# A change to a kernel

A Trainium2 kernel in Tile. Each change is traced through the code before it is run; then its result is given, and at the end why.

## The inputs

From the reference program:

~~~python
D_MODEL = 1024
BATCH = 1
SEQ = 1024
DEPTH = 1
DEC_BATCH = 8
DEC_SEQ = 1
PAST_LEN = 8192
PAGE_SIZE = 128
D_A = D_MODEL
CHUNK = 128
GW_A = 128
G_A = D_A // GW_A
D_B = D_MODEL
H_B = 16
BW_B = D_B // H_B
CONV_W = 4
C_RG = 8.0
EPS = 1e-6
SPLIT_SIZES = (D_A, D_A, D_A, D_B, D_B, D_MODEL, D_MODEL)
SPLIT_IDX = tuple(int(s) for s in np.cumsum(SPLIT_SIZES)[:-1])
D_IN = int(sum(SPLIT_SIZES))
kernel_name = "hybrid_gmlp_rglru_decoder_step"
_drawn_inputs = setup_inputs
def setup_inputs(seed: int = 0) -> dict:
    key = jax.random.key(seed)
    ks = jax.random.split(key, 24)
    f32 = jnp.float32
    n = lambda k, shape, s: jax.random.normal(k, shape, f32) * s
    a0 = jax.random.uniform(ks[19], (DEPTH, D_B), f32, 0.9, 0.999)
    p = a0 ** (1.0 / C_RG)
    lam = jnp.log(p) - jnp.log1p(-p)
    return {
        "x_prompt": n(ks[0], (BATCH, SEQ, D_MODEL), 1.0),
        "x_sample": n(ks[1], (DEC_BATCH, DEC_SEQ, D_MODEL), 1.0),
        "c_prompt": n(ks[2], (BATCH, D_MODEL), 1.0),
        "c_sample": n(ks[3], (DEC_BATCH, D_MODEL), 1.0),
        "state_rglru_h": n(ks[4], (DEPTH, DEC_BATCH, D_B), 0.5),
        "state_conv": n(ks[5], (DEPTH, DEC_BATCH, CONV_W - 1, D_B), 1.0),
        "w_ada": n(ks[6], (DEPTH, D_MODEL, 3 * D_MODEL), 0.5 * D_MODEL ** -0.5),
        "b_ada": n(ks[7], (DEPTH, 3 * D_MODEL), 0.01),
        "norm_g": 1.0 + n(ks[8], (DEPTH, D_MODEL), 0.05),
        "w_in": n(ks[9], (DEPTH, D_MODEL, D_IN), D_MODEL ** -0.5),
        "v_norm_g": 1.0 + n(ks[10], (DEPTH, D_A), 0.05),
        "w_s": n(ks[11], (DEPTH, G_A, CHUNK, CHUNK), CHUNK ** -0.5),
        "b_s": 1.0 + n(ks[12], (DEPTH, G_A, CHUNK), 0.1),
        "conv_w": n(ks[13], (DEPTH, CONV_W, D_B), CONV_W ** -0.5),
        "conv_b": n(ks[14], (DEPTH, D_B), 0.01),
        "w_rg_a": n(ks[15], (DEPTH, H_B, BW_B, BW_B), BW_B ** -0.5),
        "b_rg_a": n(ks[16], (DEPTH, D_B), 0.01),
        "w_rg_x": n(ks[17], (DEPTH, H_B, BW_B, BW_B), BW_B ** -0.5),
        "b_rg_x": n(ks[18], (DEPTH, D_B), 0.01),
        "lam": lam,
        "w_pa": n(ks[20], (DEPTH, D_A, D_MODEL), D_A ** -0.5),
        "w_pb": n(ks[21], (DEPTH, D_B, D_MODEL), D_B ** -0.5),
        "w_out": n(ks[22], (DEPTH, D_MODEL, D_MODEL), D_MODEL ** -0.5),
        "final_g": 1.0 + n(ks[23], (D_MODEL,), 0.05),
    }
def setup_inputs(seed=0):
    import zlib
    import numpy as np
    out = dict(_drawn_inputs(seed))
    spreads = {}
    factors = {'b_s': 4.782, 'b_rg_a': 31.678, 'b_rg_x': 8.0}
    for name, (base, spread) in spreads.items():
        noise = np.random.default_rng([zlib.crc32(name.encode()), seed]).standard_normal(out[name].shape)
        drawn = base * np.exp(spread * noise) if base else spread * noise
        out[name] = __import__('jax').numpy.asarray(drawn.astype(out[name].dtype))
    for name, factor in factors.items():
        out[name] = (out[name] * factor).astype(out[name].dtype)
    return out
~~~

## The kernel

This version passes the check below. Parts that the changes do not touch are left out, as marked.

~~~python
from contextlib import ExitStack
import concourse.bass as bass
import concourse.tile as tile
from concourse import mybir
from concourse.masks import make_identity
from concourse._compat import with_exitstack
F32 = mybir.dt.float32
F32R = mybir.dt.float32r
AF = mybir.ActivationFunctionType
ALU = mybir.AluOpType
P = 128
D = 1024
KT = D // P
NP = 1024
NS = 8
T = NP + NS
NT = NP // P
CH = T // 3
QW = T // 4
QP = NP // 4
HT = T // 2
HD = 512
NF = 2
EPS = 1e-6
C_RG = 8.0
NSLOT = 36
O_U, O_V, O_GA, O_XB, O_GB, O_ZA, O_ZB = (i * D for i in range(7))
V_SH, V_SC, V_NG, V_CB, V_BE, V_BO, V_LAM, V_CW, V_END = 0, 8, 16, 24, 32, 40, 48, 56, 88
class InOrder:
    def __init__(self, tc, eng, on):
        self.tc, self.eng, self.on = tc, eng, on
    def __getattr__(self, name):
        f = getattr(self.eng, name)
        def call(*args, **kwargs):
            ins = f(*args, **kwargs)
            if self.on[0]:
                self.last = self.tc.keep_in_program_order(ins).ins
            return ins
        return call
# ... lines 40 to 74 left out
):
    nc = tc.nc
    in_order = [False]
    V, A, TE = (InOrder(tc, e, in_order) for e in (nc.vector, nc.scalar, nc.tensor))
    G, S = (InOrder(tc, e, in_order) for e in (nc.gpsimd, nc.sync))
    const = ctx.enter_context(tc.tile_pool(name="const", bufs=1))
    slots = ctx.enter_context(tc.tile_pool(name="slots", bufs=NSLOT))
    sml = ctx.enter_context(tc.tile_pool(name="sml", bufs=2))
    psp = [None]
    drm = ctx.enter_context(tc.tile_pool(name="drm", bufs=1, space=bass.MemoryType.DRAM))
    win = w_in[0]
    wada = w_ada[0]
    def ctile(shape, name, dt=F32):
        return const.tile(shape, dt, tag=name, name=name)
    def slot(name, shape=None, dt=F32):
        t = slots.tile([P, T], dt, tag="s", name=name)
        if shape is None:
            return t[:, 0:T]
        n = 1
        for d in shape[1:]:
            n *= d
        v = t[:, 0:n]
        if len(shape) == 3:
            v = v.rearrange("p (a b) -> p a b", a=shape[1])
        elif len(shape) == 4:
            v = v.rearrange("p (a b c) -> p a b c", a=shape[1], b=shape[2])
        return v
    def bank(name):
        if pairs_of_banks[0]:
            return pair_bank(name)[:, 0, :]
        return psp[0].tile([P, HD], F32, tag="ps", name=name)
    def pair_bank(name):
        return psp[0].tile([P, 2, HD], F32, tag="pp", name=name)
# ... lines 108 to 110 left out
    aux, wst = [None], [None]
    def new_phase(bufs=8):
        phase.close()
        pairs_of_banks[0] = bufs == 4
        psp[0] = phase.enter_context(
            tc.tile_pool(
                name="psp", bufs=bufs, space=bass.MemoryType.PSUM, reuse_waits="tile"
            )
        )
        for pool, name in ((wst, "wst"), (aux, "aux")):
            pool[0] = phase.enter_context(tc.tile_pool(name=name, bufs=4, reuse_waits="tile"))
    new_phase()
    def half_tile(name):
        return aux[0].tile([P, HT], F32, tag="fk", name=name, bufs=5 if pairs_of_banks[0] else 3)
    def tok8(tt):
        return tt // 2 * QW + tt % 2 * P
    def tok(tt):
        return (tt % 4) // 2 * QW + tt % 2 * P
    def split(hi, lo, src, eng=None):
        A.activation(hi, src, AF.Copy)
        (eng or V).tensor_tensor(lo, src, hi.bitcast(F32), ALU.subtract)
    last_w = [None]
    def load_raw(name, shape, parts):
        raw = wst[0].tile(shape, F32, tag="raw", name=f"raw_{name}", bufs=4)
        for dst, src in parts(raw):
            last_w[0] = S.dma_start(out=dst, in_=src).ins
        return raw
    def load_split(name, shape, parts):
        raw = load_raw(name, shape, parts)
        hi = wst[0].tile(shape, F32R, tag="wf", name=f"hi_{name}", bufs=4)
        lo = wst[0].tile(shape, F32R, tag="wf", name=f"lo_{name}", bufs=4)
        split(hi[:], lo[:], raw[:])
        return hi, lo
    def load_w(name, w2d, col):
        return load_split(
            name,
            [P, KT, P],
            lambda r: [(r[:], w2d[:, col : col + P].rearrange("(k p) n -> p k n", p=P))],
        )
# ... lines 150 to 168 left out
    def warm(n):
        for _ in range(n):
            TE.matmul(wup[:, 0:P], ident, ident, start=True, stop=True)
    pre_act = ctile([P, 2], "pre_act")
    A.activation(pre_act, nhalf, AF.Silu)
    def inv_rms(name, ss, rows, n, rs=None):
        ms = sml.tile([P, 8], F32, tag="ms", name=f"ms_{name}", bufs=4)
        if rs is None:
            rs = sml.tile([P, 8], F32, tag="rs", name=f"rs_{name}", bufs=4)
        V.tensor_scalar(ms[:rows, :n], ss, 1.0 / D, EPS, ALU.mult, ALU.add)
        G.tensor_tensor(
            rs[:rows, :n], ms[:rows, :n], nhalf[:rows, 0:1].broadcast_to([rows, n]), ALU.pow
        )
        return rs[:rows, :n]
    crow = sml.tile([72, P], F32, tag="rows", name="crow", bufs=4)
    nc.sync.dma_start(out=crow[0:64, :], in_=c_sample.rearrange("b (k p) -> (b k) p", p=P))
    nc.sync.dma_start(out=crow[64:72, :], in_=c_prompt.rearrange("b (k p) -> (b k) p", p=P))
    def ada_parts(kt, half):
        rows = wada[half * HD : (half + 1) * HD]
        return lambda r: [
            (
                r[:, :, j * P : (j + 1) * P],
                rows[:, j * D + kt * P : j * D + (kt + 1) * P].rearrange("(k p) n -> p k n", p=P),
            )
            for j in range(2)
        ]
    def ada_raw(kt):
        out = []
        for q in range(2):
            if kt < 8:
                raw = slot(f"raw_ada{kt}_{q}", [P, 4, 2 * P])
            else:
                raw = wst[0].tile([P, 4, 2 * P], F32, tag="raw", name=f"raw_ada{kt}_{q}", bufs=4)
            for dst, src in ada_parts(kt, q)(raw):
                last_w[0] = nc.sync.dma_start(out=dst, in_=src).ins
            out.append(raw)
        return out
    adas = {}
    def ada_hi(kt, q):
        hi = wst[0].tile([P, 4, 2 * P], F32R, tag="wf", name=f"hi_ada{kt}_{q}", bufs=4)
        A.activation(hi[:], adar[kt][q][:], AF.Copy)
        adas[kt, q] = [hi]
    def ada_lo(kt, q):
        lo = wst[0].tile([P, 4, 2 * P], F32R, tag="wf", name=f"lo_ada{kt}_{q}", bufs=4)
        V.tensor_tensor(lo[:], adar[kt][q][:], adas[kt, q][0][:].bitcast(F32), ALU.subtract)
        adas[kt, q].append(lo)
    def ada_split(kt, q):
        ada_hi(kt, q)
        ada_lo(kt, q)
# ... lines 218 to 230 left out
    def x_src(tt):
        return x_prompt[0, tt * P : (tt + 1) * P, :] if tt < NT else x_sample[:, 0, :]
    xts = {}
    def x_load(tt):
        if tt in (6, 7):
            xt = aux[0].tile([P, D], F32, tag="x", name=f"x{tt}", bufs=2)
        else:
            xt = slot(f"x{tt}", [P, D])[0 : P if tt < NT else NS]
        xts[tt] = xt
        if tt in (6, 7):
            with tc.issue_after(last_w[0]):
                last_w[0] = nc.sync.dma_start(out=xt, in_=x_src(tt)).ins
        else:
            last_w[0] = nc.sync.dma_start(out=xt, in_=x_src(tt)).ins
    xrs = {}
    def x_sq(tt):
        rows = P if tt < NT else NS
        ss = xrs[tt] = sml.tile([P, 1], F32, tag="ssx", name=f"ssx{tt}", bufs=4)[:rows]
        A.activation(junk[:rows], xts[tt], AF.Square, accum_out=ss)
    def x_ms(tt):
        xrs[tt] = inv_rms(f"x{tt}", xrs[tt], P if tt < NT else NS, 1)
    def x_rms(tt):
        x_sq(tt)
        x_ms(tt)
    def x_scale(tt, eng):
        eng.tensor_scalar(xts[tt], xts[tt], xrs[tt], None, ALU.mult)
    vec = ctile([P, V_END], "vec")
    def vec_load(eng, parts):
        a = parts[0][0]
        e = parts[-1][0] + parts[-1][1].shape[0] // P
        vrow = sml.tile([e - a, P], F32, tag="rows", name=f"vrow{a}", bufs=4)
# ... lines 262 to 282 left out
    def vec_fin(vrow, a, e):
        ps = bank(f"vec{a}")
        TE.transpose(ps[:, 0 : e - a], vrow, ident[0 : e - a, 0 : e - a])
        A.activation(vec[:, a:e], ps[:, 0 : e - a], AF.Copy)
# ... lines 287 to 290 left out
    def wv_raw(kt):
        raw = wvr[kt] = wst[0].tile([P, 2, HD], F32, tag="raw", name=f"raw_wv{kt}", bufs=4)
        for half in range(2):
            c0 = O_V + half * HD
            last_w[0] = nc.sync.dma_start(
                out=raw[:, half], in_=win[kt * P : (kt + 1) * P, c0 : c0 + HD]
            ).ins
# ... lines 298 to 320 left out
    def ada_full(kt, q):
        if q == 0:
            adaps[kt] = bank(f"ada{kt}")
        for k in range(4):
            TE.matmul(
                adaps[kt][0:9, 0 : 2 * P],
                scf[:, 4 * q + k, 0:9],
                adar[kt][q][:, k, :],
                start=(q == 0 and k == 0),
                stop=(q == 1 and k == 3),
            )
    ats = {}
    def ada_at(kt):
        ps = adaps[kt]
        at = ats[kt] = sml.tile([9, 2, P], F32, tag="at", name=f"at{kt}", bufs=1)
        atv = at[:].rearrange("p j n -> p (j n)")
        if kt < NF:
            A.activation(atv, ps[0:9, 0 : 2 * P], AF.Copy)
        else:
            A.activation(atv, ps[32:41, 0 : 2 * P], AF.Copy)
            V.tensor_tensor(atv, ps[0:9, 0 : 2 * P], atv, ALU.add)
    def ada_ss(kt):
        ps, at = adaps[kt], ats[kt]
# ... lines 344 to 356 left out
    def make_ht(kt, t0, n):
        ps = bank(f"ht{kt}_{t0}")
        for j in range(n):
            TE.transpose(ps[:, j * P : (j + 1) * P], xts[t0 + j][:, kt * P : (kt + 1) * P], ident)
        return ps, kt, t0, n
    def h_tile(kt, half):
        if (kt, half) not in h:
            h[kt, half] = slots.tile([P, 2, HT], F32R, tag="s", name=f"h{kt}_{half}")
        return h[kt, half]
    def runs(t0, n):
        if n == 4 and t0 % 4 == 0:
            return [(0, n)]
        out, a = [], t0
        while a < t0 + n:
            b = min(t0 + n, a // 2 * 2 + 2)
            out.append((a - t0, b - a))
            a = b
        return out
    def put_h(ps, kt, t0, n, mid=None, *args):
        a8, s8 = av[:, kt, 8:9], sv[:, kt, 8:9]
        hf = sml.tile([P, HD], F32, tag="hf", name=f"hf{kt}_{t0}", bufs=1)[:, 0 : n * P]
# ... lines 378 to 397 left out
    def make_h(kt, t0, n):
        put_h(*make_ht(kt, t0, n))
# ... lines 400 to 426 left out
    def wv_hi(kt, half):
        t = slot(f"wv{kt}_{half}", [P, 2, HD], F32R)
        wv[kt, half] = (t[:, 0], t[:, 1])
        return t[:, 0], wvr[kt][:, half]
    def wv_lo(kt, half):
        hi, lo = wv[kt, half]
        V.tensor_tensor(lo, wvr[kt][:, half], hi.bitcast(F32), ALU.subtract)
    def wv_split(kt, half):
        A.activation(*wv_hi(kt, half), AF.Copy)
        wv_lo(kt, half)
    def tok_mm(ps, xhl, whl, k, rows, c0, sl, passes=(0, 1, 2)):
        xh, xl = xhl
        wh, wl = whl
        for j in passes:
            a, b = ((xh, wh), (xh, wl), (xl, wh))[j]
            TE.matmul(
                ps[0:rows, 0 : sl.stop - sl.start],
                a[:, c0 : c0 + rows],
                b[:, sl],
                start=(k == 0 and j == 0),
                stop=(k == KT - 1 and j == 2),
            )
    def packed_mm(ps, pk, whl, k, sl):
        for j, b in enumerate(whl):
            TE.matmul(
                ps[0:41, 0 : sl.stop - sl.start],
                pk[:, k, 0:41],
                b[:, sl],
                start=(k == 0 and j == 0),
                stop=(k == KT - 1 and j == 1),
            )
    def unpack(dst, ps, n):
        A.activation(dst, ps[32 : 32 + n, :], AF.Copy)
        V.tensor_tensor(dst, ps[0:n, :], dst, ALU.add)
    h0s = slice(0, HD)
    vps = {}
    def v_mm(kt, tts, half):
        for tt in tts:
            if (tt, half) not in vps:
                vps[tt, half] = bank(f"v{tt}_{half}")
        for j in range(3):
            for tt in tts:
                ht = h[kt, tt // 4]
                hx = (ht[:, 0], ht[:, 1])
                tok_mm(vps[tt, half], hx, wv[kt, half], kt, P, tok(tt), h0s, (j,))
# ... lines 472 to 580 left out
    vd = drm.tile([NP, D], F32, tag="vd", name="vd")
    def v_evac(tt, half, ps, late=False):
        st = half_tile(f"vst{tt}_{half}")[:, 0:HD]
        with tc.high_priority(offset=400 if late else 0):
            V.tensor_copy(st, ps)
            A.activation(junk[:, 0:HD], ps, AF.Square, accum_out=ssv[:, tt, half : half + 1])
        nc.sync.dma_start(out=vd[tt * P : (tt + 1) * P, half * HD : (half + 1) * HD], in_=st)
    vsr = slot("vsr", [P, D])[0:NS]
    def v_tile(tt, half):
        ps = bank(f"v{tt}_{half}")
        for k in range(KT):
            if tt < NT:
                ht = h[k, tt // 4]
                tok_mm(ps, (ht[:, 0], ht[:, 1]), wv[k, half], k, P, tok(tt), h0s)
            else:
                packed_mm(ps, hsp, wv[k, half], k, h0s)
        if tt < NT:
            v_evac(tt, half, ps, True)
        else:
            unpack(vsr[:, half * HD : (half + 1) * HD], ps, NS)
    def ht3(k0):
        ps = bank(f"ht3_{k0}")
        for j in range(4):
            c0 = (k0 + j) * P
            TE.transpose(ps[:, j * P : (j + 1) * P], xts[3][:, c0 : c0 + P], ident)
        for j in range(4):
            put_h(ps[:, j * P : (j + 1) * P], k0 + j, 3, 1)
# ... lines 608 to 640 left out
    def softplus():
# ... lines 642 to 656 left out
        V.tensor_scalar(crg, l3, C_RG, None, ALU.mult)
        V.tensor_scalar(ncrg, l3, -C_RG, None, ALU.mult)
    softplus()
    for tt in (6, 7):
# ... lines 661 to 664 left out
    def spatial_consts():
        ones1 = sml.tile([9, 2, P], F32, tag="at", name="ones1", bufs=1)[0:1, 0]
        G.memset(ones1, 1.0)
        vgr = sml.tile([KT, P], F32, tag="rows", name="vgr", bufs=4)
        w0r = sml.tile([1, KT], F32, tag="w0r", name="w0r", bufs=1)
# ... lines 670 to 689 left out
    HF = {}
    def x_forms(kp):
        a11, a21 = h[kp, 0], h[kp, 1]
        a12, a22 = h[kp + 4, 0], h[kp + 4, 1]
        f1 = slots.tile([P, 2, HT], F32, tag="s", name=f"f1_{kp}")
        f2 = slots.tile([P, 2, HT], F32, tag="s", name=f"f2_{kp}")
        f3 = slots.tile([P, 2, HT], F32, tag="s", name=f"f3_{kp}")
# ... lines 697 to 700 left out
        def form(name, src):
            t = slots.tile([P, 2, HT], F32R, tag="s", name=f"{name}_{kp}")
            split(t[:, 0], t[:, 1], src)
            HF[name, kp] = t
        V.tensor_tensor(f3[:, 0], f1[:, 1], f2[:, 1], ALU.add)
        form("S1", f3[:, 0])
        V.tensor_tensor(f3[:, 1], f3[:, 0], f1[:, 0], ALU.subtract)
        form("S2", f3[:, 1])
        HF["A11", kp], HF["A12", kp], HF["A22", kp] = a11, a12, a22
        def third():
            V.tensor_tensor(f1[:, 1], f1[:, 0], f1[:, 1], ALU.subtract)
            form("S3", f1[:, 1])
        def fourth():
            V.tensor_tensor(f2[:, 0], f2[:, 0], f3[:, 1], ALU.subtract)
            form("S4", f2[:, 0])
        return third, fourth
    ya, yb, mg = [], [], []
    sbs, xbs, scan_out = {}, {}, {}
    conv_out = {}
    def spill(tag):
        return [drm.tile([P, T], F32, tag=f"{tag}{m}", name=f"{tag}{m}") for m in range(KT)]
    yad, ybd, zad, zbd, mbd = (spill(n) for n in ("yad", "ybd", "zad", "zbd", "mbd"))
    NSPLIT = 4
    ybs = [
        drm.tile([P, 2, 2, HT], F32, tag=f"ybs{i}", name=f"ybs{i}") for i in range(NSPLIT)
    ]
    ofm = ctile([P, 20, KT], "ofm")
    def q4(t):
        return t[:, 0:T].rearrange("p (q x) -> p q x", q=4)
    FORMS = ("p1", "p6", "p5", "p2", "p7", "p3", "p4")
    XOF = {"p1": "A11", "p6": "S2", "p5": "S1", "p2": "A12", "p7": "S3", "p3": "S4", "p4": "A22"}
# ... lines 732 to 741 left out
    OPENERS = (units[0], ("B", 1))
    wr, wfs = {}, {}
    def load_unit(u):
        kind, m = u
        out = []
        if kind in "CB":
            w2d = w_pa[0] if u == ("C", 1) else w_pb[0]
            for j in range(2):
                raw = wst[0].tile([P, 2, HD], F32, tag="raw", name=f"raw_{kind}{m}_{j}", bufs=4)
# ... lines 751 to 759 left out
        for j, off in enumerate(pairs[kind]):
            raw = wst[0].tile([P, 2, HD], F32, tag="raw", name=f"raw_{kind}{m}_{j}", bufs=4)
# ... lines 762 to 768 left out
    def sums(u, f):
# ... lines 770 to 772 left out
        if f == ("p4" if first else "p6"):
            t = wst[0].tile([P, 2, HD], F32, tag="wt", name=f"wt_{u[0]}{u[1]}", bufs=1)
            wr[u].append(t)
            eng.tensor_tensor(t[:, 0], ry[:, 0], rx[:, 0], ALU.subtract)
            eng.tensor_tensor(t[:, 1], ry[:, 1], t[:, 0], ALU.subtract)
            if first:
                t4 = half_tile("wt4")[:, 0:HD]
                wr[u].append(t4)
                eng.tensor_tensor(t4, rx[:, 1], t[:, 1], ALU.subtract)
        elif f == "p7":
            eng.tensor_tensor(ry[:, 0], ry[:, 1], ry[:, 0], ALU.subtract)
        elif f == "p4":
            t = wr[u][2]
            eng.tensor_tensor(t[:, 1], rx[:, 1], t[:, 1], ALU.subtract)
    def prep(u, f):
        rx, ry = wr[u][0:2]
        src = {
            "p1": lambda: rx[:, 0],
            "p2": lambda: rx[:, 1],
            "p3": lambda: ry[:, 1],
            "p7": lambda: ry[:, 0],
            "p5": lambda: wr[u][2][:, 0],
            "p6": lambda: wr[u][2][:, 1],
            "p4": lambda: wr[u][3] if u in OPENERS else wr[u][2][:, 1],
        }[f]()
        w = wst[0].tile([P, 2, HD], F32R, tag="wf", name=f"wf_{u[0]}{u[1]}{f}", bufs=3)
        split(w[:, 0], w[:, 1], src)
        wfs[u, f] = w
    def seven(u, f, ps, start):
        w = wfs.pop((u, f))
        for c in range(2):
            sl = slice(c * QW, (c + 1) * QW)
            n = 0
            for kp in range(4):
                x = (YF if u[0] == "B" else HF)[XOF[f], kp]
                ks = slice(kp * P, (kp + 1) * P)
                for a, b in ((0, 0), (0, 1), (1, 0)):
# ... lines 810 to 818 left out
    def h2(t):
        return t.rearrange("p (c x) -> p c x", c=2)
    FIRST = ("p1", "p4", "p2", "p6", "p5", "p7", "p3")
    stages = [
        (u, f)
        for u in units
        for f in ((None,) * 8 if u[0] == "C" else FIRST if u in OPENERS else FORMS)
    ]
    later = []
    side = {}
    def ahead(n, step):
        if n < len(stages) and stages[n][1]:
            step(*stages[n])
    def unit(n0, u, use):
# ... lines 833 to 838 left out
        def copy_out(key, src):
            t[key] = half_tile(f"{key}_{name}")
            A.activation(h2(t[key][:]), src, AF.Copy)
        def evac(f):
            if f == "p1":
                copy_out("s1", va)
            elif f == "p6":
                V.tensor_tensor(vb, vb, h2(t["s1"][:]), ALU.add)
                copy_out("u2", vb)
            elif f == "p5":
                copy_out("p5", vc)
            elif f == "p2":
                use("x", 0, va)
            elif f == "p7":
                V.tensor_tensor(h2(use("y", 1, t["p5"])), vb, h2(t["p5"][:]), ALU.add)
            elif f == "p3":
                V.tensor_tensor(h2(use("y", 0, t["u2"])), vc, h2(t["u2"][:]), ALU.add)
            elif first:
                copy_out("p4", vd_)
            else:
                use("x", 1, vb)
            if first and f == "p7":
                V.tensor_tensor(vb, vb, h2(t["p4"][:]), ALU.add)
                use("x", 1, vb)
        for j, f in enumerate(FIRST if first else FORMS):
            bank_of = {"p1": pa_, "p2": pa_, "p6": pb_, "p7": pb_, "p4": pd_, "p5": pc_, "p3": pc_}
            now = later[:]
            later.clear()
            seven(u, f, bank_of[f], f in ("p1", "p6", "p5") or (first and f == "p4"))
            for step in now:
                step()
            later.append(lambda f=f: evac(f))
            if n0 + j > 0:
                ahead(n0 + j + 2, prep)
# ... lines 873 to 875 left out
    def classical(n0, u, w, ys, use):
        ps = [pair_bank(f"{u[0]}{u[1]}_{q}") for q in range(4)]
        for j in range(8):
# ... lines 879 to 882 left out
            for k in range(4 * part, 4 * part + 4):
                xh, xl = ys(k, q % 2)
                ks = slice(k // 2 * P, k // 2 * P + P)
                for c in range(2):
                    sl = slice(c * QW, (c + 1) * QW)
                    for i, (a, b) in enumerate(((hi, xh), (hi, xl), (lo, xh))):
                        TE.matmul(
                            ps[q][:, c, 0:QW],
# ... lines 891 to 897 left out
            if part:
                later.append(lambda q=q: use(q // 2, q % 2, ps[q][:, :, 0:QW]))
            ahead(n0 + j + 2, prep)
            ahead(n0 + j + 4, sums)
# ... lines 902 to 905 left out
    def use_g(m):
        def use(which, half, src):
            sl = slice(half * HT, (half + 1) * HT)
            if which == "x":
                d = h2(t3s[m][:, sl])
                V.tensor_tensor(d, src, d, ALU.mult)
            else:
                if half == 1:
                    t1s[m] = slot(f"t1_{m}")
                return t1s[m][:, sl]
        return use
    def silu(t):
        A.activation(t, t, AF.Silu)
    def z_store(out, half, d):
        S.dma_start(out=out[:, half * HT : (half + 1) * HT], in_=d[:])
    def z_late(m, step):
        if step == 0:
            z_x(m, 0, zxs.pop(m))
            return
        for half, d in zys[m][step - 1 : step]:
            A.activation(d[:], d[:], AF.Sigmoid)
            later.append(lambda half=half, d=d: z_store(zbd[m], half, d))
    def use_z(m):
        zys[m] = []
        def use(which, half, src):
            if which == "y":
                zys[m].append((half, src))
                return src[:]
            if half == 0:
                zxs[m] = src
            else:
                z_x(m, 1, src)
        return use
    def z_x(m, half, src):
        d = half_tile(f"za{m}_{half}")
        A.activation(h2(d[:]), src, AF.Sigmoid)
        later.append(lambda: z_store(zad[m], half, d))
    def use_r(i):
        def use(which, half, src):
# ... lines 945 to 959 left out
            else:
                if half == 1:
                    scan_out[i, "g"] = slot(f"gr{i}")
                return scan_out[i, "g"][:, half * HT : (half + 1) * HT]
        return use
    vn = {}
    def v_load(g):
        vg = slot(f"vg{g}", [P, NT, P])
        S.dma_start(
            out=vg,
            in_=vd[:, g * P : (g + 1) * P].rearrange("(n p) c -> p n c", p=P),
        )
        wsr = aux[0].tile([P, 3, P], F32, tag="c1", name=f"wsr{g}", bufs=2)
        S.dma_start(out=wsr[:, 0], in_=w_s[0, g])
        for j in (1, 2):
            S.dma_start(out=wsr[:, j], in_=b_s[0, g].partition_broadcast(P))
        vn[g] = {"v": vg, "w": wsr}
    def v_mask(g):
        wsr = vn[g]["w"]
        G.affine_select(
            out=wsr[:, 0],
            in_=wsr[:, 0],
            pattern=[[-1, P]],
            compare_op=ALU.is_ge,
            fill=0.0,
            base=0,
            channel_multiplier=1,
        )
    def v_scale(g):
        vg = vn[g]["v"]
        vf = vg
        V.tensor_tensor(
            vf,
            vf,
            rsv[:].rearrange("p (j o) -> p j o", o=1).broadcast_to([P, NT, P]),
            ALU.mult,
        )
    def v_hi(g):
        vnh = slot(f"vnh{g}", [P, NT, P], F32R)
        A.activation(vnh, vn[g]["v"], AF.Copy)
        vn[g]["h"] = vnh
    def v_lo(g):
        vg, vnh = vn[g]["v"], vn[g]["h"]
        vnl = vn[g]["l"] = slot(f"vnl{g}", [P, NT, P], F32R)
        V.tensor_tensor(vnl, vg, vnh.bitcast(F32), ALU.subtract)
    def v_wst(g):
        wsr = vn[g]["w"]
        ps = pair_bank(f"wst{g}")
        TE.transpose(ps[:, 0, 0:P], wsr[:, 0], ident)
        def fin():
            wsb = aux[0].tile([P, 2, P], F32R, tag="c2", name=f"wsb{g}", bufs=1)
            split(wsb[:, 0], wsb[:, 1], ps[:, 0, 0:P])
            vn[g]["b"] = wsb
        later.append(fin)
    def sp_mm(g, pr):
# ... lines 1015 to 1042 left out
        later.append(fin)
    def y_a(g):
        V.tensor_tensor(t3s[g][:], t3s[g][:], t1s[g][:], ALU.mult)
        later.append(lambda: S.dma_start(out=yad[g], in_=t3s[g]))
    def col(off, i):
        return vec[:, off + i : off + i + 1]
# ... lines 1049 to 1052 left out
    def load_rgconsts():
        strow = sml.tile([64, P], F32, tag="rows", name="strow", bufs=4)
        srow = [sml.tile([96, P], F32, tag="rows", name=f"srow{j}", bufs=4) for j in range(2)]
        scv = state_conv[0].rearrange("b w (k p) -> (b w k) p", p=P)
        with tc.issue_after(last_w[0]):
            nc.sync.dma_start(
                out=strow, in_=state_rglru_h[0].rearrange("b (k p) -> (b k) p", p=P)
            )
            for j in range(2):
                nc.sync.dma_start(out=srow[j], in_=scv[j * 96 : (j + 1) * 96, :])
            nc.sync.dma_start(out=conv_sample[0, :, 0:2, :], in_=state_conv[0, :, 1:3, :])
        rgrows.extend([strow, srow])
    def rg_transposes():
        strow, srow = rgrows
        pss = consts_pair[:, 1]
        TE.transpose(pss[:, 0:64], strow, ident[0:64, 0:64])
        for j in range(2):
            TE.transpose(pss[:, 64 + 96 * j : 160 + 96 * j], srow[j], ident[0:96, 0:96])
# ... lines 1071 to 1074 left out
        def taps(off):
            return (
                vec[:, off : off + KT].rearrange("p (k o) -> p k o", o=1).broadcast_to([P, KT, NS])
            )
# ... lines 1079 to 1085 left out
    def load_rg(i):
        t = rgw[i] = aux[0].tile([P, 4, 64], F32, tag="c1", name=f"rgw{i}", bufs=2)
        for wr_, order in ((w_rg_a, (0, 3)), (w_rg_x, (1, 2))):
            for hd, c in enumerate(order):
                for r in (0, 64):
                    S.dma_start(out=t[r : r + 64, c, :], in_=wr_[0, 2 * i + hd])
    def rg_split(i):
        bdt = aux[0].tile([P, 2, 2 * P], F32R, tag="c3", name=f"bdt{i}", bufs=1)
        split(bdt[:, 0], bdt[:, 1], rgw[i][:].rearrange("p c j -> p (c j)"))
        rgw[i] = [bdt[:, j].rearrange("p (g n) -> p g n", g=2) for j in range(2)]
    def conv(i, half, taps):
        if half == 0 and taps[0] == 0:
            conv_out[i] = [slot(f"xc{i}")]
        xx, xc = xbs[i], conv_out[i][0]
        c0 = half * HD
        d = xc[:, c0 : c0 + HD]
        for k in taps:
            x = xx[:, c0 + k : c0 + k + HD]
            if k == 0:
                A.activation(d, x, AF.Identity, bias=col(V_CB, i), scale=col(V_CW, i))
            else:
                V.scalar_tensor_tensor(d, x, col(V_CW + 8 * k, i), d, ALU.mult, ALU.add)
    def conv_s(i):
        xx, xc = xbs[i], conv_out[i][0]
        V.scalar_tensor_tensor(
            xc[:, NP:T], ofm[:, 12:20, i], col(V_CW + 24, i), pre[:, i, :], ALU.mult, ALU.add
        )
        V.tensor_copy(ofm[:, 1:4, i], xx[:, NP : NP + 3])
    def conv_split(i, hd):
        xc = conv_out[i][0]
        xt = slot(f"x{'eo'[hd]}{i}", dt=F32R)
        conv_out[i].append(xt)
        r, q = (slice(0, 64), slice(64, P))[:: 1 - 2 * hd]
        A.activation(xt[r], xc[r], AF.Copy)
        V.tensor_tensor(xt[q], xc[r], xt[r].bitcast(F32), ALU.subtract)
    gates = {}
    def gate(i, hd, c):
# ... lines 1123 to 1126 left out
        for b in range(2):
            c0 = (2 * c + b) * QW
            for j, wb in enumerate(rgw[i]):
                TE.matmul(
                    ps[:, b, 0:QW],
# ... lines 1132 to 1136 left out
        def fin():
            to = slice(64 * hd, 64 * hd + 64)
            for g in range(2):
                rows = slice(64 * (g ^ hd), 64 * (g ^ hd) + 64)
                A.activation(
                    h2(gates[i][g][to, c * HT : (c + 1) * HT]),
                    ps[rows, :, 0:QW],
                    AF.Sigmoid,
                    bias=vec[rows, (V_BE, V_BO)[hd] + i : (V_BE, V_BO)[hd] + i + 1],
                )
        later.append(fin)
    def chain(i, step):
        xc = conv_out[i][0]
        r, ig = gates[i]
        if step == "tanh":
            scan_out[i] = slot(f"th{i}")
            A.activation(scan_out[i], r, AF.Tanh, scale=crg[:, i : i + 1])
            return
        th = scan_out[i]
        if step == "in":
            V.tensor_tensor(ig[:], ig[:], xc[:], ALU.mult)
        elif step == "exp":
            A.activation(r, r, AF.Exp, scale=ncrg[:, i : i + 1])
        elif step == "sq":
            sq = scan_out[i, "sq"] = slot(f"sq{i}")
            A.activation(sq, r, AF.Square)
        elif step == "mul":
            sq = scan_out[i, "sq"]
            V.scalar_tensor_tensor(th[:], sq[:], 1.0, th[:], ALU.add, ALU.mult)
        elif step == "sqrt":
            A.activation(th, th, AF.Sqrt)
        elif step == "gin":
            V.tensor_tensor(ig[:], th[:], ig[:], ALU.mult)
        elif step == "scan":
            V.tensor_tensor_scan(th[:, 0:NP], r[:, 0:NP], ig[:, 0:NP], 0.0, ALU.mult, ALU.add)
        elif step == "end":
            V.tensor_tensor(th[:, NP:T], r[:, NP:T], h0v[:, i, :], ALU.mult)
            V.tensor_tensor(th[:, NP:T], th[:, NP:T], ig[:, NP:T], ALU.add)
            V.tensor_copy(ofm[:, 0:1, i], th[:, NP - 1 : NP])
            V.tensor_copy(ofm[:, 4:12, i], th[:, NP:T])
    def y_rnn(i):
        gr, th = scan_out[i, "g"], scan_out[i]
        g4 = q4(gr)
        V.tensor_tensor(
            g4[:, :, 0:QP], g4[:, :, 0:QP], th[:, 0:NP].rearrange("p (q x) -> p q x", q=4), ALU.mult
        )
        V.tensor_tensor(
            g4[:, :, QP:QW], g4[:, :, QP:QW], th[:, NP:T].rearrange("p (q x) -> p q x", q=4), ALU.mult
        )
        if i < KT - 1:
            later.append(lambda: S.dma_start(out=ybd[i], in_=gr))
    def y_hi(i):
        A.activation(scan_out[i][:].bitcast(F32R), scan_out[i, "g"], AF.Copy)
        S.dma_start(out=ybs[i][:, :, 0, :], in_=h2(scan_out[i][:]))
    def y_lo(i):
        gr = scan_out[i, "g"]
        V.tensor_tensor(scan_out[i][:], gr, scan_out[i], ALU.subtract)
        S.dma_start(out=ybs[i][:, :, 1, :], in_=h2(scan_out[i][:]))
    YA, YF, yraw, ysum = {}, {}, {}, {}
    def ya_tile(k, half):
        t = YA[k, half] = slots.tile([P, 2, HT], F32R, tag="s", name=f"yp{k}_{half}")
        if k % 2 == 0 and half == 0:
            YF["A11", k // 2] = t
        elif k % 2:
            YF[("A12", "A22")[half], k // 2] = t
        return t
    def yb_parts(k):
        for half in range(2):
            G.dma_start(out=ya_tile(k, half), in_=ybs[k][:, half])
    def yb_raw(k):
        yraw[k] = slot(f"ybr{k}")
        S.dma_start(out=yraw[k], in_=ybd[k])
    def yb_split(k):
        for half in range(2):
            t = ya_tile(k, half)
            split(t[:, 0], t[:, 1], yraw[k][:, half * HT : (half + 1) * HT])
    def y_sums(kp, step=None):
        x, y = yraw[2 * kp], yraw[2 * kp + 1]
        x0, x1, y0, y1 = x[:, 0:HT], x[:, HT:T], y[:, 0:HT], y[:, HT:T]
        todo = (
            (y1, x1, y1, ALU.add),
            (x1, x0, x1, ALU.subtract),
            (x0, y1, x0, ALU.subtract),
            (y0, y0, x0, ALU.subtract),
        )
        for args in todo if step is None else todo[step : step + 1]:
            V.tensor_tensor(*args)
    ysd = [[drm.tile([P, T], F32, tag=f"ysd{p}{j}", name=f"ysd{p}{j}") for j in range(2)] for p in range(3)]
    def y_early(kp, step):
        if step == 0:
            yb_raw(2 * kp)
            yraw[2 * kp + 1] = scan_out[2 * kp + 1, "g"]
        elif step < 5:
            y_sums(kp, step - 1)
        else:
            for j in range(2):
                S.dma_start(out=ysd[kp][j], in_=yraw.pop(2 * kp + j))
    def y_late(kp):
        for j in range(2):
            t = ysum[2 * kp + j] = slot(f"ysr{2 * kp + j}")
            S.dma_start(out=t, in_=ysd[kp][j])
    def y_form(kp, name):
        x, y = ysum[2 * kp], ysum[2 * kp + 1]
        src = {"S1": y[:, HT:T], "S2": x[:, 0:HT], "S3": x[:, HT:T], "S4": y[:, 0:HT]}[name]
        t = YF[name, kp] = slots.tile([P, 2, HT], F32R, tag="s", name=f"y{name}_{kp}")
        split(t[:, 0], t[:, 1], src)
    sbt = {}
    def sb_load(m, halves_):
        if halves_:
            for half in range(2):
                t = sbt[m, half] = half_tile(f"sb{m}_{half}")[:]
                S.dma_start(out=t, in_=zbd[m][:, half * HT : (half + 1) * HT])
            return
        t = slot(f"sb{m}")
        S.dma_start(out=t, in_=zbd[m])
        for half in range(2):
            sbt[m, half] = t[:, half * HT : (half + 1) * HT]
    def pb_put(m, half, src):
        d = sbt[m, half]
        V.tensor_tensor(h2(d), src, h2(d), ALU.mult)
        later.append(lambda: S.dma_start(out=mbd[m][:, half * HT : (half + 1) * HT], in_=d))
    def use_b(u):
        def use(which, half, src):
            if which == "x":
                pb_put(2 * u, half, src)
                return None
            later.append(lambda: pb_put(2 * u + 1, half, h2(src[:])))
            return src[:]
        return use
    def do_states(_, w):
        pso = [bank(f"pso{j}") for j in range(2)]
        orow = [sml.tile([96, P], F32, tag="rows", name=f"orow{j}", bufs=4) for j in range(2)]
        ofv = ofm[:].rearrange("p q k -> p (q k)")
        for j, (a, n) in enumerate(((0, 96), (96, 64))):
            TE.transpose(pso[j][0:n, 0:P], ofv[:, a : a + n], ident)
            A.activation(orow[j][0:n, :], pso[j][0:n, 0:P], AF.Copy)
# ... lines 1273 to 1285 left out
    def do_gate(k, w):
        if k == 0:
            pg.extend((bank("pg0"), bank("pg1")))
        for j, wj in enumerate(w):
            for half in range(2):
                TE.matmul(
# ... lines 1292 to 1297 left out
        if k == KT - 1:
            gsm = gts["s"] = slot("gsm", [P, D])[0:9]
            gbc = gts["p"] = slot("gbc", [P, D])
            grow = drm.tile([1, D], F32, tag="grow", name="grow")
# ... lines 1302 to 1308 left out
    def y_load(name, src, out, k):
        yr = slot(f"{name}r{k}")
        S.dma_start(out=yr, in_=src[k])
        out.append(yr)
    def y_split(name, out, k):
        yh, yl = slot(f"{name}h{k}", dt=F32R), slot(f"{name}l{k}", dt=F32R)
        split(yh, yl, out[k])
        out[k] = (yh, yl)
    pat = {}
    def pa_load(m):
        sa, mb = slot(f"sa{m}"), slot(f"mb{m}")
        S.dma_start(out=sa, in_=zad[m])
        S.dma_start(out=mb, in_=mbd[m])
        pat[m] = sa, mb
        mg.append((slot(f"mgh{m}", dt=F32R), slot(f"mgl{m}", dt=F32R)))
# ... lines 1324 to 1353 left out
    wsrc = {"pa": (w_pa[0], 0)}
    todo = list(ops)
    loaded = []
    ready = {}
    def fetch_load():
        if not todo:
            return
        kind, i = todo.pop(0)
        if kind == "gate":
            raw = load_raw(
                f"gate{i}", [P, D], lambda r: [(r[:], wada[i * P : (i + 1) * P, 2 * D : 3 * D])]
            )
        else:
            w2d, off = wsrc[kind]
            raw = load_raw(
                f"{kind}{i}",
                [P, KT, P],
                lambda r: [
                    (r[:], w2d[:, i * P : (i + 1) * P].rearrange("(k p) n -> p k n", p=P))
                ],
            )
        loaded.append((kind, i, raw))
    def fetch_split():
        if not loaded:
            return
        kind, i, raw = loaded.pop(0)
        if kind == "gate":
            hi, lo = (slot(f"gw{i}_{j}", [P, D], F32R) for j in range(2))
        elif i == 2:
            hi, lo = (slot(f"pa{i}_{j}", [P, KT, P], F32R) for j in range(2))
        else:
            hi, lo = (
                wst[0].tile([P, KT, P], F32R, tag="wf", name=f"{kind}{i}_{j}", bufs=4) for j in range(2)
# ... lines 1387 to 1390 left out
    new_phase(bufs=4)
    load_unit(units[0])
    for kp in range(3):
        for step in x_forms(kp):
# ... lines 1395 to 1399 left out
    v_tile(3, 1)
    for t, step in enumerate(x_forms(3)):
        side.setdefault(1 + t, []).append(step)
    consts_pair = pair_bank("consts")
    spatial_consts()
    do_rgconsts()
    ssv1 = ctile([P, NT], "ssv1")
    V.tensor_tensor(ssv1, ssv[:, :, 0], ssv[:, :, 1], ALU.add)
    rsv = ctile([P, NT], "rsv")
    inv_rms("v", ssv1[:], P, NT, rsv)
    G.tensor_tensor(vgb, vsr, vgb, ALU.mult)
    nc.sync.dma_start(out=chunk_v_sample[0, :, 0, :], in_=vgb)
    load_rg(0)
    def do(f, *args):
        return lambda: f(*args)
    def at(t, f, *args):
        side.setdefault(t, []).append(do(f, *args))
    def silu_of(tiles, k):
        silu(tiles[k] if tiles is t1s else tiles[k, "g"])
    EARLY = (27, 28, 29, 30, 31)
    def recurrent(i):
        n = pos["R", i]
        at(n + 5, conv, i, 0, (0, 1))
        at(n + 6, conv, i, 0, (2, 3))
        at(n + 6, rg_split, i)
        at(n + 7, conv, i, 1, (0, 1, 2))
        at(n + 8, conv, i, 1, (3,))
        at(n + 8, conv_s, i)
        at(n + 8, conv_split, i, 0)
        at(n + 10, gate, i, 0, 0)
        at(n + 9, conv_split, i, 1)
        at(n + 11, gate, i, 0, 1)
        at(n + 12, gate, i, 1, 0)
        at(n + 13, gate, i, 1, 1)
        last = i + 1 == KT
        at(n + 15 + 4 * last, silu_of, scan_out, i)
        if i > 0:
            at(n + 15 + 4 * last, silu_of, t1s, i - 1)
            if not last:
                at(n + 17, y_a, i - 1)
        steps = ("tanh", "in", "exp", "sq", "mul", "sqrt", "gin", "scan", "end")
        last = i + 1 == KT
        when = (14, 15, 15, 16, 17, 17, 18, 19, 20) if last else (14, 15, 16, 17, 18, 18, 19, 20, 22)
        for t, step in zip(when, steps):
            at(n + t, chain, i, step)
        at(n + 23 - 2 * last, y_rnn, i)
        if i < NSPLIT:
            at(n + 24, y_hi, i)
            at(n + 25, y_lo, i)
        if i in (1, 3, 5):
            at(n + 24, y_early, i // 2, 0)
            for step, t in enumerate(EARLY):
                at(n + t, y_early, i // 2, 1 + step)
        if i + 1 < KT:
            at(n + 9, load_rg, i + 1)
    def spatial(g, n):
        at(n - 9, v_load, g)
        at(n - 7, v_mask, g)
        at(n - 7, v_wst, g)
        at(n - 7, v_scale, g)
        at(n - 6, v_hi, g)
        at(n - 5, v_lo, g)
        at(n - 3, sp_mm, g, 0)
        at(n - 2, sp_mm, g, 1)
    for i in range(KT):
        recurrent(i)
        spatial(i, pos["G", i] + 5 * (i + 1 == KT))
        for step in range(3):
            at(pos["Z", i] + 5 + step, z_late, i, step)
    cw = {}
    def w_split(u, j):
        hi, lo = (slot(f"w{u[0]}{u[1]}_{j}_{p}", [P, 2, HD], F32R) for p in range(2))
        split(hi, lo, wr[u][j][:])
        cw.setdefault(u, []).append((hi, lo))
    c = pos["C", 0]
    for k in range(NSPLIT):
        at(c - 6 + k // 2, yb_parts, k)
    at(c - 4, yb_raw, 4)
    at(c - 4, yb_raw, 5)
    at(c - 3, yb_raw, 6)
    at(c - 3, w_split, ("C", 0), 0)
    at(c - 2, w_split, ("C", 0), 1)
    at(c - 1, yb_split, 4)
    at(c, yb_split, 5)
    at(c, yraw.__setitem__, 7, None)
    side[c][-1] = lambda: yraw.__setitem__(7, scan_out[KT - 1, "g"])
    at(c + 1, yb_split, 6)
    at(c + 2, yb_split, 7)
    at(c, y_a, KT - 2)
    at(c + 1, silu_of, t1s, KT - 1)
    at(c + 3, y_a, KT - 1)
    at(c - 1, y_late, 0)
    at(c, y_late, 1)
    at(c + 2, y_late, 2)
    at(c + 9, y_sums, 3)
    at(c + 9, lambda: ysum.update({k: yraw[k] for k in (6, 7)}))
    for kp, t in ((0, 2), (1, 4), (2, 6), (3, 9)):
        for name, t in (("S2", t), ("S1", t + 1), ("S3", t + 1 + kp % 2), ("S4", t + 2)):
            at(c + t, y_form, kp, name)
    for m in range(2):
        at(c + 2, sb_load, m, True)
    for m in range(2, KT):
        at(pos["B", m // 2] + 0, sb_load, m, False)
    d = pos["C", 1]
    for k, (a, b) in enumerate(
        ((-9, -7), (-8, -6), (-6, -4), (-5, -3), (-4, -2), (-3, -1), (-2, 0), (-1, 1))
    ):
        at(d + a, y_load, "ya", yad, ya, k)
        at(d + b, y_split, "ya", ya, k)
    at(d - 2, w_split, ("C", 1), 0)
    at(d - 1, w_split, ("C", 1), 1)
    for m in range(2):
        at(d + 2, pa_load, m)
    at(d + 2, fetch_load)
    at(d + 5, fetch_split)
    users = {"R": use_r, "Z": use_z, "G": use_g, "B": use_b}
    for n, u in enumerate(units):
        if n == 0:
            in_order[0] = True
        if n + 1 < len(units):
            load_unit(units[n + 1])
        if u == ("C", 0):
            classical(
                pos[u],
                u,
                cw[u],
                lambda k, half: (YA[k, half][:, 0], YA[k, half][:, 1]),
                lambda j, half, src: pb_put(j, half, src),
            )
        elif u == ("C", 1):
            classical(
                pos[u],
                u,
                cw[u],
                lambda k, half: [y[:, half * HT : (half + 1) * HT] for y in ya[k]],
                lambda j, half, src: pa_put(j, half, src),
            )
        else:
            unit(pos[u], u, users[u[0]](u[1]))
    for step in later:
# ... lines 1540 to 1544 left out
    def wo_load(k):
        raw = load_raw(f"wo{k}", [P, D], lambda r: [(r[:], w_out[0][k * P : (k + 1) * P, :])])
        hi, lo = slot(f"woh{k}", [P, D], F32R), slot(f"wol{k}", [P, D], F32R)
        split(hi[:], lo[:], raw[:])
        wo[k] = (hi, lo)
    acts = {"pa": do_pa, "gate": do_gate}
    for kind, i in ops:
# ... lines 1552 to 1554 left out
        if (kind, i) == ("pa", 3):
            do_states(0, None)
        if (kind, i) == ("pa", KT - 1):
            for k in range(2):
                wo_load(k)
        acts[kind](i, ready.pop((kind, i), None))
    gbc, gsm = gts["p"], gts["s"]
    for k in range(2, KT):
# ... lines 1563 to 1566 left out
    def y_dst(tt):
        return y_prompt[0, tt * P : (tt + 1) * P, :] if tt < NT else y_sample[:, 0, :]
    def halves(step):
        return [slice(c, c + step) for c in range(0, D, step)]
    xr, ssq = {}, {}
    def residual(tt, ps, sl, n):
        rows = P if tt < NT else NS
        if tt not in xr:
            xr[tt] = aux[0].tile([P, D], F32, tag="xr", name=f"xr{tt}", bufs=3)[0:rows]
            with tc.issue_after(last_w[0]):
                nc.sync.dma_start(out=xr[tt], in_=x_src(tt))
            ssq[tt] = sml.tile([P, 4], F32, tag="sso", name=f"sso{tt}", bufs=4)
# ... lines 1579 to 1590 left out
        if n == 0:
            V.tensor_scalar(ss[:, 3:4], ss[:, 0:1], D * EPS, None, ALU.add)
        if sl.stop < D:
            if n > 0:
                V.tensor_tensor(ss[:, 3:4], ss[:, 3:4], ss[:, n : n + 1], ALU.add)
        else:
            ms = sml.tile([P, 1], F32, tag="ms", name=f"ms_o{tt}", bufs=4)[0:rows]
            rs = sml.tile([P, 1], F32, tag="rs", name=f"rs_o{tt}", bufs=4)[0:rows]
# ... lines 1599 to 1602 left out
    def finish(tt):
        rs = ssq[tt]
        c = 640
        V.tensor_scalar(xr[tt][:, 0:c], xr[tt][:, 0:c], rs, None, ALU.mult)
        A.activation(xr[tt][:, c:D], xr[tt][:, c:D], AF.Copy, scale=rs)
        for sl in (slice(0, c), slice(c, D)) if tt < NT else (slice(0, D),):
            nc.sync.dma_start(out=y_dst(tt)[:, sl], in_=xr[tt][:, sl])
# ... lines 1610 to 1635 left out
_INS = [
# ... lines 1637 to 1640 left out
_OUTS = [
# ... lines 1642 to 1644 left out
def kernel(**inputs):
# ... lines 1646 to 1648 left out
    nc = bacc.Bacc("TRN2", target_bir_lowering=False, num_devices=1)
    arrays, args = {}, []
    for name in _INS:
        a = np.ascontiguousarray(inputs[name])
        arrays[f"in_{name}_dram"] = a
        args.append(
            nc.dram_tensor(
# ... lines 1656 to 1658 left out
    for i, shape in enumerate(_OUTS):
        args.append(nc.dram_tensor(f"out_{i}_dram", shape, F32, kind="ExternalOutput").ap())
    with tile.TileContext(nc) as tc:
        tile_hybrid_step(tc, *args)
    r = run_bass_kernel_spmd(nc, [arrays], core_ids=[0])
    return tuple(r.results[0][f"out_{i}_dram"] for i in range(len(_OUTS)))
~~~

## The check

Each version is built for the chip and then run in the instruction-level simulator with its race detector on. The run must end, and the outputs must be finite and agree with the reference within bounds. A version can fail by a data race, a semaphore race, a deadlock, NaN or inf, wrong values, a read of memory that it has not written, or a refusal by the build. The simulator fills memory that was never written with NaN and refuses most reads of bytes that still belong to an earlier tile. Tile gives a tile its slot at its first write; tiles of one tag take their slots in the order in which the code first writes them, while other ready work may be reordered; a deadlock over slots is found when the kernel is built.

## Change 1, to the kernel above

~~~diff
--- before.py
+++ after.py
@@ -1416,7 +1416,7 @@
         side.setdefault(t, []).append(do(f, *args))
     def silu_of(tiles, k):
         silu(tiles[k] if tiles is t1s else tiles[k, "g"])
-    EARLY = (27, 28, 29, 30, 31)
+    EARLY = (35, 36, 37, 38, 39)
     def recurrent(i):
         n = pos["R", i]
         at(n + 5, conv, i, 0, (0, 1))
@@ -1447,7 +1447,7 @@
             at(n + 24, y_hi, i)
             at(n + 25, y_lo, i)
         if i in (1, 3, 5):
-            at(n + 24, y_early, i // 2, 0)
+            at(n + 33, y_early, i // 2, 0)
             for step, t in enumerate(EARLY):
                 at(n + t, y_early, i // 2, 1 + step)
         if i + 1 < KT:
~~~

### Trace

1. Inventory.
 - Hunk 1: `EARLY` goes from (27..31) to (35..39). This moves `y_early` steps 1 to 5: four in-place `y_sums` on V, then the two S stores to `ysd`.
 - Hunk 2: step 0 goes from `n + 24` to `n + 33`. This moves `yb_raw(2*kp)`, which takes a slot of tag "s", and the binding of `yraw[2*kp+1]` to `gr`.
 - No shape, bank or index changes. Lifetimes in the 36-slot pool change.

2. Positions. The `units` lines are left out. `v_load` at `pos["G", i] - 9` must not be negative for i=0, and `y_rnn(7)` at n+21 must precede `yb_split(7)` at c+2. Both fit the order R, Z, G with 21 stages per i: Z at n+7, G at n+14, c = 168. For i = 1, 3, 5, n is 21, 63, 105, so the last store falls at 60, 102, 144.

3. Could a store to `ysd` now follow its load? `y_late` runs at c-1, c and c+2 (167, 168, 170). The stores are at 144 or earlier, so DRAM order stands. `ybd[2*kp]` is stored about a period before n+33, so the reload sees written bytes.

4. Does `gr` still hold the right data at n+35? `y_rnn` finishes it at n+23, for i = 1 and 3 `y_lo` reads it at n+25, and the store to `ybd` is issued through `later` at n+24. Nothing writes `scan_out[i, "g"]` for odd i after `y_rnn` and before `yraw` uses it. Values stand.

5. Slots held for the whole R/Z/G stretch: `FORMS` has seven entries and kp four, with `HF` holding one [P, 2, HT] tile each. That is 28 slots of 1032 words, and 36 - 28 = 8 remain for everything else.

6. Old timing, middle trip, current i=2 at offset t (the previous i=1 is at t+21). `ybr1` and `gr1` were live at t = 3..10 and freed by the store at n+31, t = 10. At t = 14 the live set is t1 and t3 of i=1, which last until `y_a` at t = 17 and its store at 18, then `xc2`, `gr2`, two gate tiles, t3 of i=2 and `th2`. That makes 8. The allocation lines of `gate` and `sp_mm` are left out; the gate tiles and t3 are taken as slots from their full-T indexing.

7. Around t = 11 this count reaches 10, with `xe2`, `xo2`, `vnh2`, `vnl2` beside the gates. Does that contradict the passing kernel? Those four are last read by PE matmuls at t = 11 to 13, and a gate evacuation on A can wait for PE to free them. The excess resolves by waiting, so 8 is a workable figure.

8. New timing: `ybr` loads at t = 12, and `gr1` and `ybr` stay live until the S store at n+39, t = 18. At t = 14 the set is the eight of step 6 plus `gr1` and the ybr tile: 10 tiles for 8 slots. `th2` is written by A in `A.activation(scan_out[i], r, AF.Tanh, ...)` and must wait for two releases.

9. Which releases can come while A stands at `th2`? `xc2` is freed by V's "in" at t = 15: one. t1 and t3 need `silu_of(t1s, i-1)` on A at t = 15, behind the stalled instruction. `gr1` and `ybr` need all four `y_sums` on V (t = 14 to 17) and then the store.

10. Can V reach the t = 17 sum? Unit G starts at t = 14. Its p1 evacuation is `copy_out("s1", va)` on A at t = 15, and its p6 evacuation at t = 16 is `V.tensor_tensor(vb, vb, h2(t["s1"][:]), ALU.add)`. A queues `s1` behind `th2`, since `in_order[0]` is True and every call goes through `keep_in_program_order`. V therefore stops at t = 16, and the sum of t = 17 lies behind it. The cycle is: `th2` on A waits for a slot, the slot for the store, the store for V, V for `s1` on A.

11. Could the scheduler move the sums ahead? Both engines are pinned to program order and first writes of a tag keep code order, so no reordering opens the cycle. The old window closed at t = 10, before these tiles existed.

12. Weighing. Data order, DRAM order and values close in steps 3 and 4. What remains is the slot cycle of steps 8 to 10, which the build would find. Its uncertainty is the unseen allocation of gate tiles and t3. The forecast is a deadlock over the "s" slots.

Verdict before the run: it deadlocks (chance of passing: 17 in 100).

### Result

The version deadlocked.

~~~text
DeadlockException: Deadlock detected!
Tile th2_3677 (needed by I-3678, InstActivation from kernel.py::35) is waiting for a slot of tag 's' of pool 'slots' (bufs=36); all of that tag's slots are held by S1_0_1421, S1_1_1444, S1_2_1467, S1_3_1533, S2_0_1425, S2_1_1448, S2_2_1471, S2_3_1537, S3_0_1429, S3_1_1452, S3_2_1475, S3_3_1651, S4_0_1433, S4_1_1456, S4_2_1479, S4_3_1684, gr1_2542, gr2_3317, h0_0_177, h1_0_242, h2_0_346, h3_0_411, h4_0_493, h4_1_913, h5_0_578, h5_1_935, h6_0_663, h6_1_978, h7_0_734, h7_1_1000, ig2_3521, r2_3520, t1_1_3589, t3_1_3319, xc2_3335, ybr0_3596.
Tile wt_R3_3806 (needed by I-3807, InstTensorTensor from kernel.py::35) is waiting for a slot of tag 'wt' of pool 'wst' (bufs=1); all of that tag's slots are held by wt_Z3_3557.
If the tiles on a line above must be live at the same time, raise bufs= for their tag or give some of them another tag.
  line 1661, in kernel: with tile.TileContext(nc) as tc:
~~~

## Trying a fix

Steps 8 to 10 found this fault: th2_3677 finds all 36 slots taken, 28 by forms and eight by others, among them gr1_2542 and ybr0_3596; only one t3 is listed. A repair must keep both `y_early` tiles out until that peak has passed.

~~~diff
--- before.py
+++ after.py
@@ -1226,5 +1226,5 @@
         if step == 0:
             yb_raw(2 * kp)
-            yraw[2 * kp + 1] = scan_out[2 * kp + 1, "g"]
+            yb_raw(2 * kp + 1)
         elif step < 5:
             y_sums(kp, step - 1)
@@ -1417,5 +1417,5 @@
     def silu_of(tiles, k):
         silu(tiles[k] if tiles is t1s else tiles[k, "g"])
-    EARLY = (35, 36, 37, 38, 39)
+    EARLY = (40, 41, 42, 43, 44)
     def recurrent(i):
         n = pos["R", i]
@@ -1448,5 +1448,5 @@
             at(n + 25, y_lo, i)
         if i in (1, 3, 5):
-            at(n + 33, y_early, i // 2, 0)
+            at(n + 39, y_early, i // 2, 0)
             for step, t in enumerate(EARLY):
                 at(n + t, y_early, i // 2, 1 + step)
~~~

Reloading the odd tile from `ybd` lets `gr1` go before `th2`. At n + 39 `xc2`, `sq2` and `t1_1` are past use, leaving about five transient tiles including `t3_1`; the two reloads make seven, and `vg` and `vnh` reach at most eight as `t3_1` goes. The stores at n + 44 still likely precede `y_late`. The risk is the left-out unit order, with little spare room near `vnh`; a pass is more likely than not. Chance of passing: 83 in 100.

The patched version passed the check.

The pass confirms that the slot cycle is gone; the patched version was not run on a chip. The patch cures the fault and keeps the sums late, but gives up reusing `gr` in place for a reload from `ybd`. "must keep both" is false: keeping `gr1` out alone would have freed the missing slot. The forecast's counts rest on the guessed unit order. On its period of 21 stages, "`sq2`" being past use at n + 39 is false: `mul` of the next i falls in that same stage, at its own n + 18, and `recurrent` registers the reloads first. So six transient tiles are left there and the two reloads make eight, which still fit beside the 28 forms. No run tested a hunk alone.

## Why change 1 failed

The case turns on the slot rule stated under the check, joined to `keep_in_program_order`: when all slots are held, a first write pinned on A can take one only if some release does not depend on later work on A. Likely V stopped at a weight split whose `hi` A had not yet written. In the first kernel the stores at n+31 came ahead of that first write.

On a chip. The build stops while the instructions are being ordered, so no program exists and nothing reaches a chip.

The trace in hindsight. The forecast was right. Step 8 decided it: `gr1` and `ybr` held across the tanh.

Step 6's "t3 of i=2" is false: the message lists `t3_1` and no t3_2. So step 6's 8 is 7, step 8's "10 tiles for 8 slots" is 9, and "two releases" is one. Step 6's `ybr1` is a wrong name: for i = 1, kp is 0, and `yb_raw(2 * kp)` loads `ybr0`, as the message says.

Step 9's "`xc2` is freed" is false here: the message still lists `xc2`. That one release would have sufficed, so V likely stopped before "in", earlier than step 10's t = 16.

Step 10's "Unit G starts at t = 14" is likely Z3: `wt_Z3` directly precedes `wt_R3` in a one-slot tag. The same `copy_out` argument holds for it.

Step 11's "before these tiles existed" is false: `xc2` starts at n+5, before offset 10.

Step 2's order R, Z, G is likely false for the same reason, since it would put `wt_G2`, not `wt_Z3`, just before `wt_R3`. Step 7's `vnh2` and `vnl2` at t = 11 rest on that order and likely fall with it. The gate and t3 allocations rested on left-out lines. The message settles that the gate tiles and t3 take "s" slots.

To carry over. When a change delays the last read of tiles in a full pool, list by name the holders at each first write of that tag that the longer lifetimes now span. Where they fill the pool, check that at least one release does not wait, through any engine, for work pinned behind that write.
